# A change to a kernel

A Trainium2 kernel in Tile. Each change is traced through the code before it is run; then its result is given, and at the end why.

## The inputs

From the reference program:

~~~python
D_MODEL = 1024
BATCH = 1
SEQ = 1024
DEPTH = 2
GRID_W = 64
CTX_LEN = 256
EPS = 1e-6
D_FF = 4 * D_MODEL
D_FOURIER = D_MODEL // 2
FOURIER_GROUPS = 4
FOURIER_CH = D_FOURIER // FOURIER_GROUPS
D_SSM = D_MODEL - D_FOURIER
SSM_GROUP = 16
SSM_GROUPS = D_SSM // SSM_GROUP
SSM_STATE = 64
DT_MIN = 0.001
DT_MAX = 0.1
DA_HEAD_DIM = 64
DA_V_DIM = 2 * DA_HEAD_DIM
DA_HEADS = D_MODEL // DA_V_DIM
ROPE_THETA = 10000.0
Q_BLOCK = 128
N_EVEN = (DEPTH + 1) // 2
N_ODD = DEPTH // 2
kernel_name = "hybrid_fourier_s5_diffattn_prefix_dit"
F32 = jnp.float32
_first_inputs = setup_inputs
_narrow_inputs = setup_inputs
~~~

The reference program's inputs, by name, type and shape:

~~~text
x: float32 [1, 1024, 1024]
c: float32 [1, 1024]
ctx: float32 [1, 256, 1024]
c_ctx: float32 [1024]
norm1_g: float32 [2, 1024]
norm2_g: float32 [2, 1024]
ada_w: float32 [2, 1024, 6144]
ada_b: float32 [2, 6144]
mlp_w1: float32 [2, 1024, 4096]
mlp_w2: float32 [2, 4096, 1024]
ev_w_in: float32 [1, 1024, 1024]
ev_w_out: float32 [1, 1024, 1024]
ssm_a_re: float32 [1, 2, 32, 64]
ssm_a_im: float32 [1, 2, 32, 64]
ssm_log_dt: float32 [1, 2, 32]
ssm_b_re: float32 [1, 2, 32, 64, 16]
ssm_b_im: float32 [1, 2, 32, 64, 16]
ssm_c_re: float32 [1, 2, 32, 16, 64]
ssm_c_im: float32 [1, 2, 32, 16, 64]
ssm_d: float32 [1, 512]
ssm_w_glu: float32 [1, 512, 512]
ssm_b_glu: float32 [1, 512]
od_w_in: float32 [1, 1024, 3072]
od_w_out: float32 [1, 1024, 1024]
od_q_norm: float32 [1, 64]
od_k_norm: float32 [1, 64]
od_lambda: float32 [1, 4, 64]
od_head_norm: float32 [1, 128]
~~~

## The kernel

This version passes the check below. Parts that the changes do not touch are left out, as marked.

~~~python
import math
import numpy as np
import concourse.bass as bass
import concourse.tile as tile
from concourse import mybir
from concourse.masks import make_identity
F32 = mybir.dt.float32
F32R = mybir.dt.float32r
I32 = mybir.dt.int32
AF = mybir.ActivationFunctionType
ALU = mybir.AluOpType
AX = mybir.AxisListType
D = 1024
SEQ = 1024
CTX = 256
# ... lines 16 to 19 left out
NC = 161
# ... lines 21 to 27 left out
    for _ in range(3):
# ... lines 29 to 35 left out
ALL = [(0, 512), (512, 512), (1024, 256)]
MIX = [(0, 512), (1024, 256), (512, 512)]
class Buf:
    def __init__(self, t, n, pool=None):
        self.t, self.n, self.pool = t, n, pool
    def v(self, *shape, p=(0, 128), o=0):
        n = int(np.prod(shape))
        a = self.t[p[0]:p[1], o:o + n]
        if len(shape) > 1:
            names = "abcdefg"[:len(shape)]
            a = a.rearrange("p (%s) -> p %s" % (" ".join(names), " ".join(names)),
                            **{c: s for c, s in zip(names[1:], shape[1:])})
        return a
# ... lines 49 to 52 left out
    def free(self):
        self.pool.release()
class Ring:
    def __init__(self, pool, name, bufs, n, dt):
        self.pool, self.name, self.n, self.dt, self.bufs, self.i = pool, name, n, dt, bufs, 0
    def next(self, dt=None):
        self.i += 1
        return Buf(self.pool.tile([128, self.n], dt or self.dt, name=f"{self.name}_{self.i}", tag="t"), self.n)
    def v(self, *shape, **kw):
        return self.next().v(*shape, **kw)
    def free(self):
        self.pool.release()
# ... lines 65 to 67 left out
    def v(self, *shape):
        return self.places.pop(0)
class Alt:
    def __init__(self, rings, k=1):
        self.rings, self.k, self.i = rings, k, 0
    def v(self, *shape):
        r = self.rings[self.i // self.k % len(self.rings)]
        self.i += 1
        return r.v(*shape)
# ... lines 77 to 91 left out
class Stream:
    def __init__(self, k):
        self.k, self.src, self.raw, self.tiles, self.held = k, [], {}, {}, {}
        self.nl = self.ns = self.ng = self.nd = 0
        self.limit, self.eng = None, ("a", "p")
        self.extra, self.depth, self.turn = [], 2, 0
    def add(self, ap, ring="W"):
        self.src.append((ap, ring))
    def load(self):
        if self.nl < min(len(self.src), self.limit or len(self.src)):
            self.turn = (self.turn + 1) % (3 + len(self.extra))
            v = self.k.R.v(1024) if self.turn < 3 else self.extra[self.turn - 3]
            self.k.nc.sync.dma_start(out=v, in_=self.src[self.nl][0])
            self.raw[self.nl] = v
            self.nl += 1
    def ahead(self, elo=None):
        while self.nl < min(self.ns + self.depth, self.limit or len(self.src)):
            self.load()
        while self.ns in self.raw and self.room():
            self.split(elo)
    def room(self):
        ring = self.src[self.ns][1]
        return ring in self.k.wring and self.held.get(ring, 0) < self.k.wring[ring][1]
# ... lines 115 to 122 left out
        self.held[name] = self.held.get(name, 0) + 1
        self.k.split(self.raw.pop(i), t.v(2, 1024)[:, 0], t.v(2, 1024)[:, 1], self.eng[0], elo or self.eng[1])
        self.tiles[i] = t
# ... lines 126 to 134 left out
        for _ in range(n):
# ... lines 136 to 138 left out
class Kern:
    def __init__(self, tc, I, out, dbg=None):
        self.tc, self.nc, self.I, self.out, self.dbg = tc, tc.nc, I, out, dbg or {}
        self.uid = 0
        self.bg, self.small, self.put_off = [], [], False
    def _pool(self, name, bufs, side):
        self.uid += 1
        return self.tc.alloc_tile_pool(name=f"{name}{self.uid}", bufs=bufs,
                                       side={"L": "left", "R": "right"}[side], reuse_waits="tile")
# ... lines 148 to 150 left out
    def ring(self, name, bufs, n, r=False, side="L"):
        pool = self._pool(name, bufs, side)
        return Ring(pool, f"{name}{self.uid}", bufs, n, F32R if r else F32)
# ... lines 154 to 182 left out
        for _ in range(n):
# ... lines 184 to 197 left out
    def go(self, gen, n=None):
        while n is None or n > 0:
            try:
                next(gen)
            except StopIteration:
                break
            n = None if n is None else n - 1
# ... lines 205 to 216 left out
    def drip(self, n=1):
        for _ in range(min(n, len(self.small))):
            self.small.pop(0)()
# ... lines 220 to 222 left out
    def tt(self, o, a, b, op):
        self.vec_op(self.nc.vector.tensor_tensor, out=o, in0=a, in1=b, op=op)
    def vcopy(self, o, a):
        self.vec_op(self.nc.vector.tensor_copy, out=o, in_=a)
    def ptt(self, o, a, b, op):
        self.nc.gpsimd.tensor_tensor(out=o, in0=a, in1=b, op=op)
# ... lines 229 to 240 left out
        mm(ps, lhsT=lh, rhs=rh, start=first, stop=False)
        mm(ps, lhsT=lh, rhs=rl, start=False, stop=False)
        mm(ps, lhsT=ll, rhs=rh, start=False, stop=last)
# ... lines 244 to 248 left out
        for t0, n in LAT:
# ... lines 250 to 257 left out
        for _ in range(3):
# ... lines 259 to 270 left out
    def norm_scale(self, acc, n, wait, gap):
        nc, m = self.nc, n // 128
        for _ in range(wait):
            yield
        ps = self.pb()
# ... lines 276 to 288 left out
        for _ in range(gap):
# ... lines 290 to 312 left out
    def norm(self, layer, which, t0, n, acc, wait=1, gap=2):
        yield from self.norm_scale(acc, n, wait, gap)
        y, last = self.rs, None
        for d in range(9):
            if d < 8:
                cur = self.norm_apply(layer, which, t0, n, y, d)
# ... lines 319 to 324 left out
    def setup(self):
        nc, I = self.nc, self.I
        self.pp = None
        self.psum_std()
        self.spare, self.ready, self.alt = (5, 6), {}, True
# ... lines 330 to 338 left out
        self.dd = a(4, 16, dma="ssm_dd")
# ... lines 340 to 344 left out
        small = a(40)
        self.cs = small[:, 0:16].rearrange("p (a b) -> p a b", a=8)
        self.zc = small[:, 16:24].rearrange("p (a b) -> p a b", a=2)
        self.zb = small[:, 24:30]
        self.onec, self.msk, self.nlam, self.gs = (small[:, i:i + 1] for i in range(30, 34))
        self.W, self.R = self.ring("W", 3, 2048, True), self.ring("R", 3, 1024)
        self.E, self.S = self.ring("E", 5, 512), self.ring("S", 6, 32)
        self.wring = {"W": [self.W, 3]}
        self.ws = Stream(self)
# ... lines 354 to 369 left out
    def fin_mod(self, layer, j, conds=(0, 1)):
# ... lines 371 to 377 left out
    def ada_dve(self, layer):
        nc, I = self.nc, self.I
# ... lines 380 to 413 left out
    def exp_small(self, o, x, tmp):
        ts, tt, stt = self.ts, self.tt, self.stt
# ... lines 416 to 426 left out
        tt(k, k, z, ALU.subtract)
# ... lines 428 to 430 left out
    def cexp_small(self, o, x_re, x_im, tmp):
        ts, tt, stt = self.ts, self.tt, self.stt
        e, k, r, z, s, c, b, w = tmp[:8]
        n = len(self.small)
        self.exp_small(e, x_re, tmp[8:])
        first, n = self.cut(n), len(self.small)
# ... lines 437 to 441 left out
        m = len(self.small)
# ... lines 443 to 446 left out
        sine, m = self.cut(m), len(self.small)
# ... lines 448 to 451 left out
        self.small += self.merge(sine, self.cut(m))
# ... lines 453 to 458 left out
        tt(r, c, s, ALU.subtract)
        tt(r, r, w, ALU.mult)
        tt(s, s, r, ALU.add)
        tt(c, c, r, ALU.subtract)
# ... lines 463 to 470 left out
        self.small += self.merge(first, self.cut(n))
        tt(o[0], e, c, ALU.mult)
        tt(o[1], e, s, ALU.mult)
    def ada_load(self, layer, j, k, slot):
        w = slot()
        self.nc.sync.dma_start(out=w, in_=self.I["ada_w"][layer, 128 * k:128 * k + 128, 1024 * j:1024 * j + 1024])
        return w
    def ada_pe(self, layer, j, slot, ahead, w=None, then=None):
        nc, w = self.nc, [] if w is None else w
        while len(w) < ahead:
            w.append(self.ada_load(layer, j, len(w), slot))
        yield
        for k in range(8):
# ... lines 484 to 487 left out
            if k % 2:
                for _ in range(2):
                    if len(w) < 8:
                        w.append(self.ada_load(layer, j, len(w), slot))
                    elif then:
                        then[1].append(self.ada_load(layer, then[0], len(then[1]), slot))
                yield
        row = self.E.v(512)
        nc.scalar.copy(row[0:98], self.PS[7][0:98])
# ... lines 497 to 501 left out
        for c in range(2):
            nc.scalar.copy(m[:, :, :, c], pt.rearrange("p (b k h x) -> p k h b x", k=2, h=2, x=32)[..., c])
        yield
        for c in range(2):
            o = self.modc[:, layer, c, j].rearrange("p (h b) -> p h b", h=2)
            self.ptt(o, m[:, 0, :, c], m[:, 1, :, c], ALU.add)
            self.ptt(o, o, self.adab[:, layer, 8 * j:8 * j + 8].rearrange("p (h b) -> p h b", h=2), ALU.add)
        self.fin_mod(layer, j)
    def ssm_params(self, par, e, t):
        nc, tt = self.nc, self.tt
        sm = [e[:, i] for i in range(14)]
        pw = self.pwb.v(9, 2, 32)
        dt, xr, xi = sm[0:3]
        self.exp_small(dt, par[:, 2], sm[3:6])
        tt(xr, par[:, 0], dt, ALU.mult)
        tt(xi, par[:, 1], dt, ALU.mult)
        self.cexp_small((pw[:, 1, 0], pw[:, 1, 1]), xr, xi, sm[3:14])
        nc.gpsimd.memset(pw[:, 0, 0], 1.0)
        nc.gpsimd.memset(pw[:, 0, 1], 0.0)
        f0, f1 = (self.bpb.v(32, o=32 * i) for i in range(2))
        m, t0, q = sm[3:6]
        t1 = pw[:, 1, 1]
        tt(m, par[:, 0], par[:, 0], ALU.mult)
        tt(t0, par[:, 1], par[:, 1], ALU.mult)
        tt(m, m, t0, ALU.add)
        self.vec_op(nc.vector.reciprocal, out=m, in_=m)
        self.ts(t0, pw[:, 1, 0], -1.0, ALU.add)
        tt(f0, t0, par[:, 0], ALU.mult)
        tt(q, t1, par[:, 1], ALU.mult)
        tt(f0, f0, q, ALU.add)
        tt(f0, f0, m, ALU.mult)
        tt(f1, t1, par[:, 0], ALU.mult)
        tt(q, t0, par[:, 1], ALU.mult)
        tt(f1, f1, q, ALU.subtract)
        tt(f1, f1, m, ALU.mult)
        for n in (1, 2, 4):
            a, b = pw[:, 1:n + 1], pw[:, n]
            o = pw[:, n + 1:2 * n + 1]
            w = [t[:, r, 0:n] for r in range(2)]
            B = [b[:, i].unsqueeze(1).to_broadcast([128, n, 32]) for i in range(2)]
            for r in range(2):
                tt(o[:, :, r], a[:, :, 0], B[r], ALU.mult)
                tt(w[r], a[:, :, 1], B[1 - r], ALU.mult)
            for r in range(2):
                tt(o[:, :, r], o[:, :, r], w[r], ALU.add if r else ALU.subtract)
        a8 = pw[:, 8].rearrange("p r (d g) -> p r d g", d=2)
        for k in range(2):
# ... lines 549 to 565 stand in the diff
                def pq(r):
                    if d == 0:
                        return self.pwb.raw(r * 32 + col, [[1, 2], [64, 9], [0, 16]])
                    return self.pwb.raw(8 * 64 + r * 32 + col, [[1, 2], [-64, 9], [0, 16]])
                def cv(r):
                    return self.cb.raw(r * 512 + col * 16, [[16, 2], [0, 9], [1, 16]])
                for i, op in ((0, ALU.subtract), (1, ALU.add)):
                    o = Wb.v(2, 9, 16, o=1168 * i + 592 * d + 144 * g0)
                    tt(o, pq(0), cv(i), ALU.mult)
                    t = T()
                    tt(t, pq(1), cv(1 - i), ALU.mult)
                    tt(o, o, t, op)
                    yield
        self.Wc[c] = Wb
    def ssm_k(self, c):
        nc, Wb, bb = self.nc, self.Wc.pop(c), self.bbb
        for ri in range(2):
            for gg in range(2):
                src = Wb.raw(ri * 1168 + 16, [[144, 8], [1, 128]], p=(64 * gg, 64 * gg + 64))
                dst = self.Wd[c, 64 * ri:64 * ri + 64].rearrange("p (g e t) -> p g e t", g=8, e=2)[:, :, gg]
                self.nc.sync.dma_start(out=dst, in_=src)
        BP = self.bpb.v(2, 2, 4, 32)
        for gg in range(2):
            q = (64 * gg, 64 * gg + 64)
            for ri in range(2):
                nc.scalar.activation(out=self.bpb.raw(256 * ri + 16 * gg, [[128, 2], [32, 4], [1, 16]], p=q),
                                     in_=bb.raw(512 * ri + 64 * c, [[256, 2], [16, 4], [1, 16]], p=q),
                                     func=AF.Copy, scale=1.0 - 2.0 * ri)
        yield
        ps = self.bank(4)
        for d in range(2):
            for ri in range(2):
                for gp in range(4):
                    o = 1168 * ri + 608 * d + 144 * gp
                    nc.tensor.matmul(ps[32 * gp:32 * gp + 32, 128 * d:128 * d + 128], lhsT=BP[:, ri, d, gp],
                                     rhs=Wb.v(128, o=o), start=ri == 0, stop=ri == 1)
        yield
        Kb = self.E.next()
# ... lines 604 to 615 stand in the diff
            return self.pwb.raw(ri * 32 + col, [[1, 4], [0, 16], [64, 8]])
        def bv(ri):
            return self.bbb.raw(ri * 512 + col * 16, [[16, 4], [1, 16], [0, 8]])
        V, T = self.Vr.v(2, 4, 16, 8), self.E.v(4, 16, 8)
        for r in range(2):
            tt(V[:, r], pv(0), bv(r), ALU.mult)
            tt(T, pv(1), bv(1 - r), ALU.mult)
# ... lines 623 to 629 stand in the diff
                nc.tensor.transpose(ps[:, 128 * gp:128 * gp + 128], V[:, r, gp].rearrange("p a b -> p (a b)"),
                                    self.ident)
            nc.scalar.copy(VT[:, r].rearrange("p a b -> p (a b)"), ps)
        return VT
    def proj_cm(self, w, t0, n, every=8):
        ps = self.bank(0, 1, 2, 3)[:, :n]
        hh, hl = self.hv(t0, n)
        for k in range(8):
            self.mm3(ps, w[:, 0, k], w[:, 1, k], hh[:, k], hl[:, k], k == 0, k == 7)
            if k % every == every - 1:
                self.step()
        return ps
    def proj_parts(self, w, t0, n, end):
        ps = self.bank(0, 1, 2, 3)[:, :n]
        hh, hl = self.hv(t0, n)
        for k in range(8):
# ... lines 646 to 648 left out
            if k % 2:
                yield
    def s_proj(self, w, t0, n, beside):
        ps, (hh, hl) = [self.bank(0, 1, 2, 3)[:, :n] for _ in w], self.hv(t0, n)
        for k in range(8):
            assert self.ready.get(t0, 0) > k
            for p, a in zip(ps, w):
                self.mm3(p, a[:, 0, k], a[:, 1, k], hh[:, k], hl[:, k], k == 0, k == 7)
            beside(k)
        return ps
    def s_store(self, ct, ps, t0, n):
        nc, z = self.nc, self.zs[ct % len(self.zs)]
        j0 = 33 + t0 // 8 if t0 < SEQ else 0
        nc.scalar.copy(z[:, :, j0:j0 + n // 8], ps.rearrange("p (c s) -> p s c", s=8))
        if t0 == SEQ:
# ... lines 664 to 670 stand in the diff
        nc = self.nc
        for gp in range(4):
            ps = self.bank(4, 5, 6)
            o = ps[:, 0:2 * NC].rearrange("p (r j) -> p r j", r=2)
            for ri in range(2):
                for gg in range(2):
                    nc.tensor.matmul(o[64 * gg:64 * gg + 64, ri], lhsT=VT[:, ri, gp, 64 * gg:64 * gg + 64],
                                     rhs=U[gp // 2][:, 2 * (gp % 2) + gg], start=True, stop=True)
            off = d * 162 * 32 + 32 * (1 - d) + 4 * c + gp
            nc.scalar.copy(self.xh.raw(off, [[16, 2], [32, NC]]), o)
    def recur(self, T):
        v, h, L = self.nc.vector, self.xh, 162 * 32
        at = lambda d, i: d * L + 32 * i
        runs = [(0, 33, 32), (33, 161, 161)]
        n = 0
        for lo, hi, end in runs:
            steps = hi - lo - 1
            for s in range(steps):
                cur = [at(0, lo + s + 1), at(1, end - s - 1)]
                prev = [at(0, lo + s), at(1, end - s)]
                b = T[(n // 4) % 2]
                if s == 0 or n % 4 == 0:
                    m = min(4 - n % 4, steps - s)
                    for d in range(2):
                        v.tensor_copy(b.raw(192 * (n % 4) + 96 * d + 32, [[192, m], [48, 2], [1, 16]]),
                                      h.raw(cur[d], [[32 - 64 * d, m], [16, 2], [1, 16]]))
# ... lines 697 to 700 left out
                for d in range(2):
                    o = 192 * (n % 4) + 96 * d
                    v.tensor_reduce(out=h.raw(cur[d], [[16, 2], [1, 16]]),
# ... lines 704 to 708 left out
    def f_proj(self, ct, w):
        nc, zp, z = self.nc, self.zp[ct], {}
        P, M = zp.v(640), zp.v(640, o=640)
        for t0, n in ALL:
            ps = self.proj_cm(w, t0, n, 4)
            z[t0] = self.E.v(n)
            nc.scalar.copy(z[t0], ps)
            if t0 == SEQ:
# ... lines 717 to 719 left out
            if t0 == 512:
                a, b = z[0], z[512]
                for o, op in ((P, ALU.add), (M, ALU.subtract)):
                    self.ptt(o[:, 0:511], a[:, 1:512], b[:, 511:0:-1], op)
                    self.ptt(o[:, 511:512], b[:, 0:1], b[:, 0:1], op)
            if t0 == SEQ:
                a = z[SEQ]
                for o, op in ((P, ALU.add), (M, ALU.subtract)):
                    self.ptt(o[:, 512:640], a[:, 1:129], a[:, 255:127:-1], op)
            yield
    def fourier(self):
        nc, I = self.nc, self.I
        Zc, Z, cm, small = self.Zcb.v(2, 4, 64), self.Zb.v(4, 2, 4, 64), self.cmb.v(128), self.zc
        jobs = [("dft_s", 0, (4,), 129, 1024, 1152), ("dft_l", 0, range(4), 257, 0, 768),
                ("dft_l", 1, range(4), 257, 256, 512)]
        tables = [(I[name][kb, lt] if name == "dft_l" else I[name], n) for name, kb, lts, n, _, _ in jobs
                  for lt in lts]
        loaded = []
        def load(i):
            if i < len(tables):
                loaded.append(self.R.v(2, tables[i][1]))
                nc.sync.dma_start(out=loaded[i], in_=tables[i][0])
        load(0)
        load(1)
        self.load_x()
        for t in (4, 0, 1, 2, 3):
            ps = self.bank(0, 1, 2, 3)
            for g in range(4):
                o = ps[:, 128 * g:128 * g + 128]
                P, M = self.zp[g].v(640), self.zp[g].v(640, o=640)
# ... lines 750 to 754 left out
            nc.scalar.copy(z.rearrange("p a g b -> p g a b"), ps.rearrange("p (g a b) -> p g a b", g=4, a=2))
        ps, quad = self.bank(4, 5, 6), (0, 64, 32, 96)
        for v in range(2):
            for p in range(2):
                for j in range(2):
                    nc.tensor.matmul(ps[64 * j:64 * j + 64, 2 * v + p:2 * v + p + 1], lhsT=cm[:, 0:64],
                                     rhs=small[:, v, 2 * p + j:2 * p + j + 1], start=True, stop=True)
            for g, q in enumerate(quad):
                nc.tensor.matmul(ps[q:q + 1, 4 + v:5 + v], lhsT=small[:, v, g:g + 1], rhs=cm[:, 64:65],
                                 start=True, stop=True)
        zb, zr = self.zb[:, 0:4], self.zb[:, 4:6]
        for v, s in enumerate((SC_LAT, SC_CTX)):
            nc.scalar.activation(out=zb[:, 2 * v:2 * v + 2], in_=ps[:, 2 * v:2 * v + 2], func=AF.Copy, scale=s)
# ... lines 768 to 770 left out
        for job, (name, _, lts, n, t0, m0) in enumerate(jobs):
            P0, Q0, P1, Q1, R = [self.bank(0, 1, 2, 3, 4, 5, 6, 7) for _ in range(5)]
            PQ = ((P0, Q0), (P1, Q1))
            for lt in lts:
# ... lines 775 to 779 left out
                for g, q in enumerate(quad):
                    nc.tensor.matmul(R[q:q + 1, :n], lhsT=z[:, 1, g, 0:1], rhs=w[:, 0], **fl)
                load(i + 2)
                i += 1
            v, m = int(job == 0), n - 1
            r64, e = self.R.v(n), [self.E.v(n) for _ in range(4)]
            for p in range(2):
                nc.scalar.activation(out=e[2 * p], in_=PQ[p][0][:, :n], func=AF.Identity,
                                     bias=zb[:, 2 * v + p:2 * v + p + 1])
                nc.scalar.activation(out=e[2 * p + 1], in_=PQ[p][1][:, :n], func=AF.Copy, scale=self.msk)
            nc.scalar.activation(out=r64[0:97], in_=R[0:97, :n], func=AF.Identity, bias=zr[0:97, v:v + 1])
# ... lines 791 to 827 left out
    def out_loads(self, u):
        nc, (c, h) = self.nc, divmod(u, 2)
        U, W, M = self.load_u(self.Ur, c, h), self.Wo.v(2, 512), self.Mo.v(4, 128)
# ... lines 831 to 833 left out
    def ssm_out(self, yS):
        nc, L = self.nc, 162 * 32
        rings = [self.ring(n, k, m) for n, k, m in (("oh", 2, 704), ("og", 2, 704), ("ou", 2, 4 * NC),
                                                    ("ow", 2, 1024), ("om", 2, 512))]
        Ho, Go, self.Ur, self.Wo, self.Mo = rings
        ld = [self.out_loads(u) for u in range(2)]
        yield
        def gather(i):
            b = Ho.next()
            for gg, ri in ((0, 0), (0, 1), (1, 0), (1, 1)):
                src = self.xh.raw(16 * ri + i, [[L + 32, 2], [32, NC]], p=(64 * gg, 64 * gg + 64))
                dst = b.raw(322 * gg, [[NC, 2], [1, NC]], p=(64 * ri, 64 * ri + 64))
                self.ts(dst, src, 1.0 - 2.0 * ri, ALU.mult)
            return b.v(2, 2, NC)
        H = [gather(0), gather(1)]
        for i in range(16):
            u, gp = divmod(i, 2)
            if gp == 0:
                (U, W, M), G = ld.pop(0), Go.v(4, NC)
            h, ps = H.pop(0), self.bank(4, 5, 6)
            for gg in range(2):
                o = ps[:, NC * gg:NC * gg + NC]
                nc.tensor.matmul(o, lhsT=M[:, 2 * gp + gg], rhs=U[:, 2 * gp + gg], start=True, stop=False)
                for d in range(2):
                    nc.tensor.matmul(o, lhsT=W[:, d, gp, gg], rhs=h[:, gg, d], start=False, stop=d == 1)
            if gp and u < 6:
                ld.append(self.out_loads(u + 2))
            if i < 14:
                H.append(gather(i + 2))
            yield
            nc.scalar.activation(out=G[:, 2 * gp:2 * gp + 2].rearrange("p a b -> p (a b)"), in_=ps[:, 0:2 * NC],
# ... lines 865 to 870 left out
        for r in rings[::-1] + [self.xh]:
            r.free()
        self.hbufs = [self.buf("hl", 8192, True) for _ in range(2)]
        h0, h1 = self.hbufs
        yS.update({0: h0.v(2, 4, 512), 512: h0.v(2, 4, 512, o=4096), SEQ: h1.v(2, 4, CTX, o=4096)})
        self.yr = self.ring("yt", 2, 8 * NC)
        for c in range(4):
            y = self.yr.v(8, NC)
            nc.sync.dma_start(out=y, in_=self.yd[c].rearrange("t c j -> c t j"))
            yield
            for t0, n in ALL[2:] + LAT:
                j0 = 33 + t0 // 8 if t0 < SEQ else 0
# ... lines 883 to 885 left out
    def glu(self, yS, yG):
        nc = self.nc
        w = [self.ws.get(2, 4, 128) for _ in range(2)]
        for t0, n in ALL[2:] + LAT:
            for co in range(4):
# ... lines 891 to 894 left out
                s, y = self.E.v(n), self.E.v(n)
# ... lines 896 to 899 left out
                if t0 == SEQ and co == 3:
                    self.ws.ahead()
# ... lines 902 to 904 left out
    def out_s(self, yG, hook):
        nc, W, late = self.nc, {}, []
        for t0, n in MIX:
            for i in range(4):
                if i not in W:
                    W[i] = self.ws.get(2, 4, 128)
                w = W[i]
                for e in range(2):
# ... lines 913 to 919 left out
                    x, g = self.xv(t0, n)[:, d], self.mod_col(0, 2, 0 if t0 < SEQ else 1)[:, d:d + 1]
                    self.stt(x, ps, g, x, ALU.mult, ALU.add)
                    late.append((t0, n, d))
                    if len(late) > 2:
                        hook(*late.pop(0))
# ... lines 925 to 930 left out
    def l0_stream(self):
        I, add = self.I, self.ws.add
        for ct in range(8):
            add(I["ev_in"][ct].rearrange("p a b -> p (a b)"))
        for i in range(4):
            add(I["ev_out"][0, i].rearrange("p a b c -> p (a b c)"))
        self.f_end = len(self.ws.src) - 1
        for i in range(2):
            add(I["glu_w"][i].rearrange("p a b c -> p (a b c)"))
        for i in range(4):
            add(I["ev_out"][1, i].rearrange("p a b c -> p (a b c)"), "G" if i else "W")
    def first(self):
        nc, I, b = self.nc, self.I, self.buf
        dt = self.tc.dram_tile
        self.Wd, self.Md = dt([4, 128, 2048], F32, name="w_d"), dt([4, 128, 8, 128], F32, name="m_d")
        self.ud, self.yd = dt([4, 128, 8, NC], F32, name="u_d"), dt([4, 8, 128, NC], F32, name="y_d")
        self.xh = b("xh", 2 * 162 * 32)
        self.xb = {0: self.xh.v(8, 512), 512: self.xh.v(8, 512, o=4096), 1024: self.xh.v(8, CTX, o=8192)}
        self.hbufs = [self.ring("hl", 1, n, True, "R") for n in (8192, 8192, 4096)]
        h0, h1, hc = (r.next(dt) for r, dt in zip(self.hbufs, (F32R, F32, F32)))
        self.hx = {0: self.halves(h0, 512)}
        self.pwb, self.bbb = b("pw", 576, side="R"), b("bb", 1024, side="R")
        V = [self.ring("V", 1, 1024, side="R")]
        self.cb, self.bpb = b("cc", 1024, side="R"), b("bp", 512, side="R")
        self.Wr, self.Wc = self.ring("sw", 2, 2336, side="R"), {}
        vt = V[0].next()
# ... lines 957 to 977 stand in the diff
        self.go(norm, 3)
# ... lines 979 to 985 stand in the diff
        self.go(norm, 1)
        W.append(self.ws.get(8, 128))
        self.go(norm, 1)
        def slots():
            while True:
                yield hc.v(1024, o=2048)
                yield hc.v(1024, o=3072)
                for _ in range(3):
                    yield self.R.v(1024)
# ... lines 995 to 1091 stand in the diff
        nc.sync.dma_start(out=self.cmb.t, in_=I["dft_c"])
        nc.gpsimd.memset(self.xh.v(32), 0.0)
        self.recur(T)
        for cts, js in (((0, 1), (3, 4)), ((2, 3), (5,))):
            A = self.ring("A", 4 if js[0] == 3 else 2, 1024, side="R")
            for j in js:
                self.later("ada", self.ada_pe(0, j, lambda: A.v(1024), A.bufs))
            for ct in cts:
                self.zp.append(b("zp", 1280))
                self.go(self.f_proj(ct, self.ws.get(8, 128)))
                self.ws.limit = self.f_end
                self.ws.done()
            self.flush()
            A.free()
        self.hx_free()
        self.x_alloc("R")
        yFb = b("yF", 2 * 4 * NTOK, True, "R")
        self.yF = yFb.v(2, 4, NTOK)
        self.Zb, self.Zcb = b("Z", 2048, side="R"), b("Zc", 512, side="R")
        f = self.fourier()
        next(f)
        for r in self.zp[::-1] + [self.cmb] + T[::-1]:
            r.free()
        self.go(f, 1)
        self.Zcb.free()
# ... lines 1117 to 1121 left out
        self.Zb.free()
        self.ws.limit = self.stop
        while next(f, 0) is None:
            self.step(3)
        self.dump("yF", self.yF[:, 0].bitcast(F32).rearrange("p a b -> p (a b)"))
        self.ws.ahead()
        self.out_f()
        self.flush()
        yFb.free()
        self.yr.free()
        h0, h1 = self.hbufs
        hc = b("hc", 4096, True)
        self.hbufs.append(hc)
        self.Y, self.Ypair = self.ring("Y", 3, 512), 2
        G = self.ring("G", 3, 2048, True, "R")
        self.wring["G"] = [G, 3]
        yG = {0: h1.v(2, 4, 512), 512: h1.v(2, 4, 512, o=4096), SEQ: hc.v(2, 4, CTX)}
# ... lines 1139 to 1141 left out
        self.hx = {t: self.halves(h, n) for h, (t, n) in zip(self.hbufs, ALL)}
        self.out_s(yG, self.norm_hook(0, 1, (0, 512, SEQ), wait=(3, 5)))
        self.dump("x1", self.xL.v(8192))
        G.free()
# ... lines 1146 to 1154 left out
    def mlp_stream(self, layer):
        I, add = self.I, self.ws.add
        up = lambda f: add(I["w1"][layer, f].rearrange("p a b -> p (a b)"))
        down = lambda f: add(I["w2"][layer, f].rearrange("p a b -> p (a b)"))
# ... lines 1159 to 1166 left out
    def mlp(self, layer, blocks, order, H, hook, before=None):
        nf, nt = DFF // 128, sum(n for _, n in blocks)
        hb = [b.v(2, nt) for b in H]
        def up(f, w, bl, steps=()):
            o = hb[f % 3]
            for t0, n in bl:
                ps = self.bank(0, 1)[:, :n]
                hh, hl = self.hv(t0, n)
                for k in range(8):
                    self.mm3(ps, w[:, 0, k], w[:, 1, k], hh[:, k], hl[:, k], k == 0, k == 7)
                    if k in steps and self.bg and self.bg[0][0][0] == "norm":
                        self.step()
                e = self.E.v(n)
# ... lines 1180 to 1183 left out
        def down(f, w, last):
            for t0, n in blocks:
                for d in range(8):
# ... lines 1187 to 1194 left out
                    g = self.mod_col(layer, 5, 0 if t0 < SEQ else 1)[:, d:d + 1]
# ... lines 1196 to 1200 left out
        w = [self.ws.get(8, 128) for _ in range(3)]
        for t0, n in order:
# ... lines 1203 to 1208 left out
        for i in range(0, nf, 2):
            down(i, [self.ws.get(8, 128) for _ in range(2)], i + 2 >= nf)
# ... lines 1211 to 1216 left out
    def lam_setup(self):
        nc, I = self.nc, self.I
# ... lines 1219 to 1226 left out
    def tables(self, stage):
        nc, I = self.nc, self.I
# ... lines 1229 to 1235 left out
    def proj_stream(self):
        for n, pi in enumerate(PANELS):
            for kp in range(4):
                ring = ("W", "H", "W", "W") if n == 0 else ("W", "W", "W", "X")
# ... lines 1240 to 1282 left out
    def attn_proj(self, begin, rings, last):
        nc = self.nc
        first, split, store = [], [], []
        for n, pi in enumerate(PANELS):
# ... lines 1287 to 1289 left out
            W = [None] * 4
            for t in range(nt):
# ... lines 1292 to 1306 left out
                for k in range(8):
# ... lines 1308 to 1315 left out
                    if k == 2 and ready:
                        k1, h1, t1, ob = ready
                        h, T = rings[0].v(8, 2, 64), rings[1].v(8, 128)
# ... lines 1319 to 1342 left out
    def core_q(self, h, half):
        src = self.qd[2 * h:2 * h + 2, :, :, 512 * half:512 * half + 512].rearrange("m e p c -> p m e c")
        if h + half == 0:
            Q = [self.R.v(2, 512).bitcast(F32R) for _ in range(2)]
            for m in range(2):
                self.nc.gpsimd.dma_start(out=Q[m], in_=src[:, m])
        else:
            Qf = self.W.v(2, 2, 512)
            self.nc.gpsimd.dma_start(out=Qf, in_=src)
            Q = [Qf[:, m] for m in range(2)]
        self.heads[h]["Q"].append(Q)
    def attn_core(self, oS, P, tail):
# ... lines 1355 to 1365 left out
        def qk(h, qt, i, part):
            K, Qf, q0 = heads[h]["K"], heads[h]["Q"][qt // 4][i], 128 * (qt % 4)
# ... lines 1368 to 1406 left out
        def power(h, qt):
            O, t2 = heads[h]["O"], heads[h]["t"]
            nc.scalar.activation(out=self.E.v(128), in_=O[:, qt], func=AF.Square,
                                 accum_out=t2[:, 0, qt:qt + 1])
        todo = []
        def drip(k):
            for _ in range(min(k, len(todo))):
                todo.pop(0)()
        def norm(h, half):
            O, t2 = heads[h]["O"][:, 4 * half:4 * half + 4], heads[h]["t"][:, :, 4 * half:4 * half + 4]
            ms, y, u = t2[:, 0], t2[:, 1], t2[:, 2]
            todo.append(lambda: self.ts(ms, ms, 1.0 / 128, ALU.mult, EPS, ALU.add))
            todo.extend(self.rstd_steps(ms, y, u))
            todo.append(lambda: self.ptt(O, O, y.unsqueeze(2).to_broadcast([128, 4, 128]), ALU.mult))
            outs.append((h, half))
        def out(h, half):
# ... lines 1423 to 1425 left out
            e = self.E.v(512)
            nc.scalar.activation(out=e, in_=self.TB, func=AF.Copy, scale=self.gs)
            hi, lo = oS[:, 0, h, 512 * half:512 * half + 512], oS[:, 1, h, 512 * half:512 * half + 512]
            todo.append(lambda: nc.vector.tensor_copy(hi, e))
            todo.append(lambda: self.ptt(lo, e, hi.bitcast(F32), ALU.subtract))
            todo.append(lambda: self.made.add((h, half)))
# ... lines 1432 to 1434 left out
        at = lambda i: seq[i] if 0 <= i < n else None
        for i in range(n + 5):
            cur, last, turned, old, done = (at(i - j) for j in range(5))
# ... lines 1438 to 1441 left out
            if cur:
                h, qt = cur
# ... lines 1444 to 1452 left out
                it = begin(*cur)
                qk(*cur, 0, cols)
# ... lines 1455 to 1461 left out
            drip(2)
            if cur:
                qk(*cur, 1, cols)
            if turned:
                turn(ti, 4)
            if cur:
# ... lines 1468 to 1471 left out
            drip(2 if cur else 99)
            if old:
                pv(old[0], items[old], (8, 9, 4, 5, 6))
            if ready:
                out(*ready.pop(0))
            if outs and not todo:
                ready.append(outs.pop(0))
# ... lines 1479 to 1482 left out
            if cur:
                expo(it, 1)
            if done and done[1] % 4 == 3:
                norm(done[0], done[1] // 4)
            tail(i - n)
        while todo or outs or ready:
            drip(99)
            tail(5)
            if ready + outs:
                out(*(ready or outs).pop(0))
    def out_attn(self, oS, hook):
        for t0, n in LAT:
# ... lines 1495 to 1516 left out
                if early:
                    for d in ds:
                        mm(d, (7,))
                        end(d)
                    self.ws.done(3)
                yield
    def norm_hook(self, layer, which, at_once=(0,), pool=False, wait=(2, 2)):
        acc = {}
        def hook(t0, n, d):
            if t0 in at_once:
                if d == 0:
                    acc[t0] = [self.Y.v(n) for _ in range(2 if pool else 1)]
                self.sumsq(acc[t0], self.xv(t0, n)[:, d], d, n)
                if d == 7:
                    self.later(("norm", t0), self.norm(layer, which, t0, n, acc[t0], *wait))
# ... lines 1532 to 1543 stand in the diff
        self.l0_stream()
        self.mlp_stream(0)
        self.proj_stream()
        self.stop = len(self.ws.src)
        for t in range(2):
            for d in range(8):
                self.ws.add(self.I["od_out"][d].rearrange("p a b -> p (a b)"), "K" if t == 0 and d == 3 else "W")
        self.mlp_stream(1)
    def hx_free(self):
        for b in self.hbufs[::-1]:
            b.free()
    def run(self, upto=99):
        with self.tc.manual_schedule():
            self.setup()
            self.weights()
            self.first()
            self.second()
        for r in (self.S, self.E, self.R, self.W, self.xL):
            r.free()
        for b in self.keep[::-1]:
            b.free()
        self.pp.release()
    def second(self):
# ... lines 1567 to 1572 left out
        self.mlp(0, ALL, MIX, [H0, H1, H2], hook, before=lambda t0, n: self.flush_norm(t0))
        H1.free()
        H0.free()
# ... lines 1576 to 1578 left out
        self.qd = dt([16, 2, 128, SEQ], F32R, name="q_d")
        self.kd = dt([16, 128, NTOK], F32R, name="kk_d")
        self.vd = dt([8, 128, 10, 128], F32, name="v_d")
        xd = dt([128, 3, SEQ], F32, name="x_d")
        xs = self.xL.v(8, SEQ)[:, 5:8]
        self.tabb = b("tab", 2304, side="R")
        rings = [self.ring("hs", 2, 1024, True, "R")]
        self.heads = {}
        self.later("tab", self.tables(rings[0].v(1024)))
        def begin(n):
            if n == 1:
                self.flush()
                nc.sync.dma_start(out=xd, in_=xs)
                H2.free()
                self.Y.free()
# ... lines 1594 to 1596 left out
                rings.append(self.ring("T", 2, 1024, side="R"))
            if n == 5:
                self.ws.extra, self.ws.depth = [], 2
        def last(t):
            if t == 4:
                e = self.S.v(1)
                nc.scalar.activation(out=e, in_=self.onec, func=AF.Exp)
                rings[1].free()
                rings[0].free()
                self.tabb.free()
                self.xC.free()
                self.Kr = self.ring("K", 2, 2560, True, "R")
# ... lines 1609 to 1612 left out
        self.wx.free()
# ... lines 1614 to 1616 left out
        self.Y, self.Ypair = self.ring("Y", 2, 512), 1
        P = [self.ring("P", 3, 1280), self.ring("R", 2, 1280), self.ring("wT", 2, 1280), self.ring("s2", 3, 32)]
        hook = self.norm_hook(1, 1, (0, 512))
        gen, self.early = self.out_attn(oS, hook), []
        def tail(i):
            if i in (-3, 0):
                self.ws.limit, self.ws.eng = None if i == 0 else self.ws.ns + 2, ("a", "v")
                if i == 0:
                    self.wring["K"] = [self.Kr.next(), 1]
                self.ws.ahead()
            if i == 3:
                nc.sync.dma_start(out=xs, in_=xd)
            if i in (-1, 0, 1) or (7, 0) in self.made and len(self.early) < 5:
                self.early.append(next(gen))
        self.attn_core(oS, P, tail)
        self.dump("oT", oS[:, 0].bitcast(F32).rearrange("p a b -> p (a b)"))
        for r in P[::-1]:
            r.free()
        self.Kr.free()
# ... lines 1636 to 1638 left out
        for _ in gen:
            pass
        self.ws.eng = ("a", "p")
        self.psum_std()
        H = [b(f"H{i}", 2 * SEQ, True) for i in range(3)]
        self.dump("x3", self.xL.v(8192))
        def put(t0, n, d):
            nc.sync.dma_start(out=self.out[:, d, t0:t0 + n], in_=self.xL.v(8, SEQ)[:, d, t0:t0 + n])
        self.mlp(1, LAT, LAT, H, put, before=lambda t0, n: self.flush_norm(t0))
        for h in H[::-1] + [hb0, self.Y, oSb]:
            h.free()
def _constants():
# ... lines 1651 to 1662 left out
    a = dft(SEQ).reshape(2, 4, 128, 513)
    big = np.stack([a[..., 0:257], a[..., 256:513]]).transpose(0, 2, 3, 1, 4)
    small = dft(CTX).transpose(1, 0, 2)
# ... lines 1666 to 1677 left out
def _layout(x, c, ctx, c_ctx, norm1_g, norm2_g, ada_w, ada_b, mlp_w1, mlp_w2, ev_w_in, ev_w_out,
            ssm_a_re, ssm_a_im, ssm_log_dt, ssm_b_re, ssm_b_im, ssm_c_re, ssm_c_im, ssm_d, ssm_w_glu,
            ssm_b_glu, od_w_in, od_w_out, od_q_norm, od_k_norm, od_lambda, od_head_norm):
    A = np.asarray
# ... lines 1682 to 1686 left out
    col = lambda a: A(a).reshape(-1, 128).T
# ... lines 1688 to 1713 left out
    dd = np.zeros((8, 16, 4, 16), np.float32)
# ... lines 1715 to 1722 left out
    sw = lambda a: a.reshape(2, 2, 16)[:, ::-1].reshape(64)
# ... lines 1724 to 1728 left out
def kernel(**inputs):
# ... lines 1730 to 1733 left out
    arrays, I = {}, {}
    for name, a in _layout(**inputs).items():
        arrays[f"in_{name}_dram"] = a
        I[name] = nc.dram_tensor(f"in_{name}_dram", a.shape, F32, kind="ExternalInput").ap()
# ... lines 1738 to 1743 left out
~~~

## The check

Each version is built for the chip and then run in the instruction-level simulator with its race detector on. The run must end, and the outputs must be finite and agree with the reference within bounds. A version can fail by a data race, a semaphore race, a deadlock, NaN or inf, wrong values, a read of memory that it has not written, or a refusal by the build. The simulator fills memory that was never written with NaN and refuses most reads of bytes that still belong to an earlier tile. Tile gives a tile its slot at its first write; tiles of one tag take their slots in the order in which the code first writes them, while other ready work may be reordered; a deadlock over slots is found when the kernel is built.

## Change 1, to the kernel above

~~~diff
--- before.py
+++ after.py
@@ -549,17 +549,21 @@
             self.vcopy(self.CA[:, :, k, k], a8[:, 0])
         self.ts(self.CA[:, :, 0, 1], a8[:, 1], -1.0, ALU.mult)
         self.vcopy(self.CA[:, :, 1, 0], a8[:, 1])
-    def ssm_bbar(self, B):
-        F0, F1 = (self.bpb.v(32, o=32 * i).unsqueeze(2).to_broadcast([128, 32, 16]) for i in range(2))
+    def ssm_bbar(self, t):
+        F = [self.bpb.v(32, o=32 * i).unsqueeze(2).to_broadcast([128, 32, 16]) for i in range(2)]
         bb, tt = self.bbb.v(2, 32, 16), self.tt
         for r in range(2):
-            t = self.E.v(32, 16)
-            tt(bb[:, r], F0, B[:, r], ALU.mult)
-            tt(t, F1, B[:, 1 - r], ALU.mult)
-            tt(bb[:, r], bb[:, r], t, ALU.add if r else ALU.subtract)
-    def ssm_w(self, c, pool, T):
-        tt = self.ptt if pool else self.tt
+            tt(t[r], bb[:, 1 - r], F[1], ALU.mult)
+            yield
+        for r in range(2):
+            tt(bb[:, r], bb[:, r], F[0], ALU.mult)
+            yield
+        for r in range(2):
+            tt(bb[:, r], bb[:, r], t[r], ALU.add if r else ALU.subtract)
+            yield
+    def ssm_w(self, c, T):
         Wb = self.Wr.next()
+        tt = self.ptt
         for d in range(2):
             for g0 in (0, 2):
                 col = d * 16 + 4 * c + g0
@@ -604,12 +608,13 @@
         K = Kb.v(240)
         nc.scalar.copy(K[:, 0:128], ps[:, 128:256])
         nc.scalar.copy(K[:, 128:240], ps[:, 16:128])
-        self.tt(K[:, 112:128], K[:, 112:128], ps[:, 0:16], ALU.add)
-        self.tt(K[:, 112:128], K[:, 112:128], self.dd[:, c], ALU.add)
+        nc.scalar.copy(Kb.v(16, o=240), ps[:, 0:16])
+        self.ptt(K[:, 112:128], K[:, 112:128], Kb.v(16, o=240), ALU.add)
+        self.ptt(K[:, 112:128], K[:, 112:128], self.dd[:, c], ALU.add)
         nc.sync.dma_start(out=self.Md[c], in_=Kb.raw(112, [[-16, 8], [1, 128]]))
         yield
-    def ssm_v(self, c, d, pool):
-        col, tt = d * 16 + 4 * c, self.ptt if pool else self.tt
+    def ssm_v(self, c, d):
+        col, tt = d * 16 + 4 * c, self.tt
         def pv(ri):
             if d == 0:
                 return self.pwb.raw(7 * 64 + ri * 32 + col, [[1, 4], [0, 16], [-64, 8]])
@@ -623,7 +628,7 @@
             tt(V[:, r], V[:, r], T, ALU.add if r else ALU.subtract)
         return V
     def ssm_vt(self, V):
-        nc, VT = self.nc, self.VTr.v(2, 4, 128)
+        nc, VT = self.nc, self.W.next(F32).v(2, 4, 128)
         for r in range(2):
             ps = self.bank(4, 5, 6)
             for gp in range(4):
@@ -664,7 +669,7 @@
             nc.gpsimd.memset(z[:, :, 32:33], 0.0)
             nc.sync.dma_start(out=self.ud[ct], in_=z)
     def load_u(self, ring, c, half):
-        u = ring.v(4, NC)
+        u = ring.v(1024)[:, 0:4 * NC].rearrange("p (g j) -> p g j", g=4) if isinstance(ring, Alt) else ring.v(4, NC)
         self.nc.sync.dma_start(out=u, in_=self.ud[c].rearrange("(g h) s j -> (h s) g j", g=8)[:, 4 * half:4 * half + 4])
         return u
     def states_in(self, c, d, VT, U):
@@ -957,21 +962,22 @@
         self.Y, self.Ypair = Fixed([hc.v(512, o=512 * i) for i in range(4)] + [vt.v(256, o=288), vt.v(256, o=544)]), 1
         self.ws.eng = ("a", "v")
         sw = self.Wr.next()
-        B, par = sw.v(2, 512), sw.v(3, 32, o=1024)
+        par = sw.v(3, 32)
         nc.sync.dma_start(out=par, in_=I["ssm_a"])
         nc.sync.dma_start(out=self.xb[0], in_=I["xt"][:, :, 0:512])
         turn, w0, self.alt, self.put_off = Turn(h1, 8), [], False, True
-        self.ssm_params(par, sw.v(14, 32, o=1120), sw.v(2, 4, 32, o=1568))
+        self.ssm_params(par, sw.v(14, 32, o=96), sw.v(2, 4, 32, o=544))
         self.put_off = False
         ada = [self.ada_pe(0, 1, turn, 8, then=(0, w0)), self.ada_pe(0, 0, turn, 8, w=w0)]
         next(ada[0])
         self.drip(28)
         norm = self.norm_full(0, 0, 0, 512)
         self.go(norm, 4)
+        self.drip(20)
         self.go(ada[0], 4)
         for _ in range(3):
             self.ws.load()
-        nc.sync.dma_start(out=B, in_=I["ssm_bt"])
+        nc.sync.dma_start(out=self.bbb.v(2, 512), in_=I["ssm_bt"])
         nc.sync.dma_start(out=self.cb.v(2, 512), in_=I["ssm_ct"])
         for t0 in (512, SEQ):
             nc.sync.dma_start(out=self.xb[t0], in_=I["xt"][:, :, t0:t0 + 512] if t0 < SEQ else I["ct"])
@@ -979,7 +985,7 @@
         self.go(ada[0])
         self.go(ada[1], 2)
         self.go(norm, 3)
-        self.drip(16)
+        self.drip(999)
         self.go(ada[1])
         self.ws.limit = 3
         W = [self.ws.get(8, 128) for _ in range(2)]
@@ -995,97 +1001,95 @@
         slot = slots()
         j2 = self.ada_pe(0, 2, lambda: next(slot), 5)
         next(j2)
-        w = [self.ssm_w(c, True, lambda: vt.v(2, 9, 16)) for c in range(3)]
-        def prep():
-            while self.small:
-                self.drip(6)
-                yield
-            yield from w[0]
-            yield from w[1]
-        prep = prep()
-        w3 = self.ssm_w(3, False, lambda: self.E.v(2, 9, 16))
+        w = [self.ssm_w(c, lambda: vt.v(2, 9, 16)) for c in range(4)]
         self.zs = [self.xh.v(8, NC, o=8 * NC * i) for i in range(3)]
         def block(t0, n, beside):
             for ct, ps in enumerate(self.s_proj(W, t0, n, beside)):
                 self.s_store(ct, ps, t0, n)
-        n1, n2 = self.norm_full(0, 0, 512, 512, 0, 0), self.norm_full(0, 0, SEQ, CTX, 0, 0)
-        def beside(cur, nxt, other):
+        n1, n2 = self.norm_full(0, 0, 512, 512, 0, 0, 1), self.norm_full(0, 0, SEQ, CTX, 0, 0)
+        def beside(cur, todo):
             def f(k):
                 self.go(cur, 1)
-                if nxt and k > 3:
-                    self.go(nxt, 1)
-                self.go(other, 1)
+                for g, n in todo(k):
+                    self.go(g, n)
             return f
-        block(0, 512, beside(norm, n1, prep))
+        block(0, 512, beside(norm, lambda k: [(n1, (k > 1) + (k > 5)), (w[0], 1)]))
         self.go(norm)
         self.go(j2, 1)
         self.go(n1, 1)
-        self.go(prep, 2)
+        for g in w[:2]:
+            self.go(g)
         self.go(j2, 1)
         self.go(n1, 1)
         self.hx[512] = self.halves(self.hbufs[1].next(), 512)
         self.go(n1, 1)
-        self.go(prep, 2)
         self.go(j2, 1)
         self.go(n1, 1)
-        self.go(prep, 2)
-        block(512, 512, beside(n1, n2, prep))
-        self.ssm_bbar(B.rearrange("p a (b c) -> p a b c", b=32))
-        nc.gpsimd.memset(self.bpb.v(512), 0.0)
-        self.go(prep)
+        K = [self.ssm_k(c) for c in range(4)]
+        bbar = self.ssm_bbar([hc.v(32, 16, o=512 * i) for i in range(2)])
+        def zero():
+            nc.vector.memset(self.bpb.v(512), 0.0)
+            yield
+        block(512, 512, beside(n1, lambda k: [(bbar, 1), (n2, int(k > 3))] + [(zero(), 1), (K[0], 1)] * (k == 6)))
+        self.go(K[0], 1)
         self.go(n1)
         self.go(n2, 1)
+        self.go(K[0])
+        self.go(w[2])
         self.go(j2)
-        self.ws.limit = None
-        for _ in range(3):
-            self.ws.load()
-        for c in (0, 1):
-            self.go(self.ssm_k(c))
-            if c == 0:
-                self.go(n2, 1)
-        prep = w[2]
+        self.ws.limit = 4
+        self.ws.load()
+        self.go(n2, 1)
+        self.go(K[1], 1)
         self.hx[SEQ] = self.halves(self.hbufs[2].next(), CTX)
         self.go(n2, 2)
-        norm = n2
-        beside = beside(n2, None, w[2])
-        block(SEQ, CTX, lambda k: (beside(k), self.go(w3, 1)))
-        self.go(norm)
+        self.go(K[1])
+        self.go(w[3])
+        block(SEQ, CTX, beside(n2, lambda k: []))
+        self.go(n2)
         for _ in W:
             self.ws.done()
-        self.go(prep)
-        self.go(self.ssm_k(2))
-        self.go(w3)
-        self.go(self.ssm_k(3))
+        self.alt = True
         W = self.ws.get(8, 128)
-        ps = self.proj_cm(W, 0, 512, 2)
-        self.alt = True
-        for r in (self.Wr, self.bpb, self.cb):
-            r.free()
-        V.append(self.ring("V", 1, 1024, side="R"))
-        self.Vr, self.VTr = Alt(V), self.ring("VT", 2, 1024, side="R")
-        zb = b("z", 8 * NC)
-        self.zs = [zb.v(8, NC)]
-        Ur = self.ring("U", 3, 4 * NC)
-        self.ws.eng = ("a", "p")
-        self.s_store(3, ps, 0, 512)
-        def rest():
-            for t0, n in ALL[1:]:
+        self.Vr = Alt([self.R, self.R, self.R, V[0]])
+        units = [(c, d) for c in range(4) for d in range(2)]
+        Vs = [self.ssm_v(*u) for u in units[:2]]
+        U = {0: [self.load_u(self.Vr, 0, j) for j in range(2)]}
+        self.zs = [self.xh.v(8, NC, o=8192)]
+        def tile3():
+            for t0, n in ALL:
                 yield from self.proj_parts(W, t0, n, lambda ps: self.s_store(3, ps, t0, n))
             self.ws.done()
-        rest = rest()
-        units = [(c, d) for c in range(4) for d in range(2)]
-        Vs = [self.ssm_v(*u, False) for u in units[:2]]
-        VT, U = [self.ssm_vt(Vs.pop(0))], {}
+        tile3, VT = tile3(), []
+        for i in range(2):
+            self.go(tile3, 3)
+            if i:
+                self.go(K[2], 1)
+            self.go(tile3, 2)
+            VT.append(self.ssm_vt(Vs.pop(0)))
+            Vs.append(self.ssm_v(*units[i + 2]))
+        self.go(K[2])
+        self.go(K[3], 1)
+        self.go(tile3)
+        self.ws.eng = ("a", "p")
         for i, (c, d) in enumerate(units):
-            if d == 0:
-                U = [self.load_u(Ur, c, j) for j in range(2)]
+            if i == 1:
+                self.go(K[3])
+                for r in (self.Wr, self.bpb, self.cb):
+                    r.free()
+                Ur = self.ring("U", 4, 4 * NC, side="R")
+            if i and d == 0 and c < 3 or i == 1:
+                U[c + 1] = [self.load_u(Ur, c + 1, j) for j in range(2)]
+            self.states_in(c, d, VT.pop(0), U[c])
             if i + 2 < 8:
-                Vs.append(self.ssm_v(*units[i + 2], i in (0, 3)))
-            self.go(rest, 2 if i < 5 else None)
-            if i < 7:
                 VT.append(self.ssm_vt(Vs.pop(0)))
-            self.states_in(c, d, VT.pop(0), U)
-        for r in [Ur, zb, self.VTr] + V[::-1] + [self.bbb, self.pwb]:
+            if i + 4 < 8:
+                Vs.append(self.ssm_v(*units[i + 4]))
+            if i in (3, 5):
+                self.ws.limit += 1
+                self.ws.ahead()
+        self.ws.limit = self.f_end
+        for r in [Ur] + V[::-1] + [self.bbb, self.pwb]:
             r.free()
         T = [b("T", 768) for _ in range(2)]
         self.cmb, self.zp = b("cm", 128), []
@@ -1532,12 +1536,12 @@
             elif d == 7:
                 self.later(("norm", t0), self.norm_full(layer, which, t0, n))
         return hook
-    def norm_full(self, layer, which, t0, n, wait=1, gap=2):
+    def norm_full(self, layer, which, t0, n, wait=1, gap=2, every=2):
         acc = [self.Y.v(n) for _ in range(self.Ypair)]
         for d in range(8):
             self.sumsq(acc, self.xv(t0, n)[:, d], d, n)
             self.drip(3)
-            if d % 2:
+            if d % every == every - 1:
                 yield
         yield from self.norm(layer, which, t0, n, acc, wait, gap)
     def weights(self):
~~~

### Trace

1. The hunks in order.
 - `ssm_bbar` becomes a generator working in place in `bbb`, with two scratch views.
 - `ssm_w` always uses gpsimd.
 - `ssm_k` stages `ps[:, 0:16]` in `Kb` at 240 and adds on gpsimd.
 - `ssm_v` always uses vector.
 - `ssm_vt` takes its tile from ring W, as F32.
 - `load_u` accepts an `Alt`.
 - `first` moves `par` to `sw` 0 and loads B into `bbb`. `drip(20)` and `drip(999)` are new, and the order of w, K, n1, n2 changes.
 - V and the first U tiles share R,R,R,V. `zs` for tile 3 lies in `xh` at 8192. U has 4 slots, and two stream advances are added at i = 3 and 5.
 - `norm_full` gains `every`.

2. Scratch layout of `sw`. `par` is 0:96, e is 96:544 (14*32), t is 544:800 (2*4*32), all inside 2336 and disjoint. All deferred vector operations are issued by `drip(999)`, before `w[0]` reads `pwb`. The third Wr tile, for `w[1]`, reuses the slot of `sw` after its last access in code order.

3. Is the in-place product right? t[0] = B1*F1 and t[1] = B0*F1 come first, then both halves are multiplied by F0, then B0*F0 - t[0] and B1*F0 + t[1]. That equals the old formula. The six yields fall at k = 0..5 of the second block; `zero()` and `K[0]` run at k = 6, so F in `bpb` is read before the memset. The scratch is hc 0:1024, in a tile that has F32 type. Its other users from the printed lines are the `Fixed` places and the `slots` at 2048 and 3072. Which place each norm takes is in hidden lines; tracked accesses would be ordered, and values are not shown to clash.

4. Do the norm counts match? n1 with `every=1` yields eight times. `(k > 1) + (k > 5)` gives 0,0,1,1,1,1,2,2 = 8. `go(g, 0)` does nothing. The four following single steps bracket `hx[512]` as before. n2 gets four steps at k = 4..7, then 1, 1, `hx[SEQ]`, 2, also as before.

5. Wr has two slots. `w[2]` follows `go(K[0])`, and `w[3]` follows `go(K[1])`; each K pops a `Wc` entry that was stored earlier. BP in `bpb` is rewritten by K[n+1] only after K[n] has ended. These close by code order, with the dependence tracked.

6. The K sum. `Kb` is 512 wide; 240:256 is written by scalar before gpsimd reads it. Gpsimd no longer has a PSUM operand to touch, which the Trainium skill's PSUM page forbids. Values are unchanged.

7. `zs` at 8192 covers 8192:9480, below 10368. It overlies `xb[SEQ]`, whose norm ended with `go(n2)`. `states_in` with d = 1 writes this range only at i = 1, after `go(tile3)`; the store DMA to `ud[3]` is an earlier tracked read.

8. Ring R and V by hand. The Alt order is V0:R, V1:R, U00:R, U01:V, V2:R, V3:R, V4:R, V5:V, V6:R, V7:R. At i = 0, V2 is transposed before V4 is made, leaving U00, V3 and V4 in R: three tiles in three slots taken from a free pool. V5 is made at i = 1 after `states_in` has finished reading U01. At i = 3 R holds V6 and V7, so one raw load fits. No overflow here.

9. Ring U: c = 1 at i = 1, c = 2 at i = 2, c = 3 at i = 4. Four tiles are live after i = 2, and U[1] is last read at i = 3. It fits. The frees are Wr, bpb, cb from the top of the right side, then Ur over V; the stack order holds. Ur takes 2576 words where 6208 were freed.

10. Ring W has three slots (`self.ring("W", 3, 2048, True)`). Now VT tiles and stream tiles share it, while `room()` compares only `held` with 3, and `ssm_vt` does not raise `held`. During tile 3: stream tile 3, VT0, VT1 = 3. After `ws.done()` in `tile3`: VT0, VT1.

11. Main loop. i = 0: pop VT0, add VT2, live VT1,VT2. A middle trip, i = 3: pop VT3, add VT5, live VT4,VT5; then limit goes from 4 to 5, raw 4 is loaded and `held` 0 < 3 lets it be split. Live: VT4, VT5, S4 = 3, full. i = 4: pop VT4, add VT6, live VT5, VT6, S4. i = 5: pop VT5, add VT7, live VT6, VT7, S4. Then limit becomes 6, `ahead()` loads raw 5, and `room()` sees `held` = 1 < 3, so it splits into S5. That is a fourth live tile for three slots.

12. Can S5 get a slot? S4 is kept for the later `f_proj`. VT6 is last read by `states_in` at i = 6, VT7 at i = 7, both after the split in the code. So S5's first write waits on a read behind it.

13. Could the later work pass it? `ws.eng` is ("a", "p"), so one half of the split is issued on scalar. `states_in` at i = 6 has four `gp` groups over banks 4, 5, 6; the fourth reuses a bank that `nc.scalar.copy(self.xh.raw(...), o)` must first empty. That copy stands behind the split on scalar, and the skill's TensorE page gives ScalarE a strict FIFO. Scalar waits on VT6, VT6 on the fourth group, the fourth group on scalar: a cycle. It breaks only if the scheduler moves the copies ahead of the split; `with self.tc.manual_schedule()` suggests code order. The body of `split` between the printed lines is left out, yet its slot source is `wring`.

14. Weighing. Values, reads and space close in steps 2 to 9. The fault met first is the W overflow at i = 5, which the build would find as a slot deadlock if code order is kept. The remaining doubt is whether ready work may be pulled ahead of the blocked split. The forecast is a deadlock.

Verdict before the run: it deadlocks (chance of passing: 36 in 100).

### Result

The version deadlocked.

~~~text
DeadlockException: Deadlock detected!
Tile W12_14_1507 (needed by I-1508, InstTensorCopy from kernel.py::234) is waiting for a slot of tag 't' of pool 'W12' (bufs=3); all of that tag's slots are held by W12_11_1436, W12_12_1463, W12_13_1494.
If the tiles on a line above must be live at the same time, raise bufs= for their tag or give some of them another tag.
  line 1743, in kernel: with _tile.TileContext(nc) as tc:
~~~

## Trying a fix

Steps 10 to 12 found this fault. Counting `next` calls on W, holders `W12_11`, `W12_12` and `W12_13` are S4, VT6 and VT7; the waiting `W12_14` is S5, split at i = 5. It must follow VT6's last read, at i = 6.

~~~diff
--- before.py
+++ after.py
@@ -1086,5 +1086,5 @@
             if i + 4 < 8:
                 Vs.append(self.ssm_v(*units[i + 4]))
-            if i in (3, 5):
+            if i in (3, 6):
                 self.ws.limit += 1
                 self.ws.ahead()
~~~

At i = 6 `states_in` has read VT6 before the advance, and no VT is made, so VT7, S4 and S5 fill the three W slots. The advance at i = 3 still counts VT4, VT5 and S4. V7 is transposed at i = 5, leaving R room for raw 5. The next split can follow VT7's read at i = 7. The remaining risk is a fault in values or ordering that the deadlock hid, since nothing has been simulated yet. Chance of passing: 79 in 100.

The patched version passed the check.

The run confirms that putting the second advance after VT6's last read removes the deadlock; the patched version was not run on a chip. The patch cures the fault: S5 now asks when a slot can come free. It gives up the load and split of raw 5 one trip earlier. `room()` still leaves VT tiles uncounted; counting them there is another place to mend. That S4 and S5 draw through `next` rests on left-out lines.

## Why change 1 failed

The message reports a tile that waits for a slot while all three slots of its tag are held. Such a wait cannot end when the release of every holder waits on work behind that tile's own first write. Before the change VT tiles had a ring of their own, `self.VTr`, with two slots, so in this loop `held` did not have to allow for a second user of W.

On a chip. The build stops while the instructions are being ordered, so no program exists and nothing reaches a chip.

The trace in hindsight. Steps 10 to 12 decided it: the uncounted VT tiles, then the fourth live tile at i = 5.

Step 7 is false in "writes this range only at i = 1": `states_in` with d = 1 writes there at i = 1, 3, 5 and 7; the first is i = 1, after `go(tile3)`, so its closing stands. Step 6 is false in "no longer": the replaced lines used `self.tt`, which issues on vector, so gpsimd had no PSUM operand before the change either; the staging copy keeps it so now that the add runs on gpsimd.

Step 13 rested on the left-out body of `split` for the engine and on a guess about `manual_schedule()`. The result settles that the split was not passed by the work that would free a slot; the exact chain through scalar stays likely. Step 3 left the `Fixed` places to hidden lines; the patched version passed with them untouched.

To carry over. When a change lets a second user draw tiles from a ring whose prefetcher keeps its own count, list the live tiles of both users at every draw from the ring, and, where it is full, check that the last read of some live tile can run without waiting for the new tile's first write.
